# A change to a kernel

A Trainium2 kernel in raw Bass. Each change is traced through the code before it is run; then its result is given, and at the end why.

## The inputs

From the reference program:

~~~python
D_MODEL = 1024
BATCH = 1
SEQ = 512
DEPTH = 2
N_MIXERS = 2
HEAD_DIM = 128
N_MAIN_HEADS = 12
N_MEM_HEADS = 4
N_MEM = 256
INNER = (N_MAIN_HEADS + N_MEM_HEADS) * HEAD_DIM
MAIN_W = N_MAIN_HEADS * HEAD_DIM
MEM_W = N_MEM_HEADS * HEAD_DIM
RET_KEY_DIM = HEAD_DIM // 2
BLOCK_Q = 128
RET_CHUNK = 128
ROPE_BASE = 10000.0
EPS = 1e-6
NEG = -1e30
FOX_IN = 3 * MAIN_W + N_MAIN_HEADS + MEM_W + INNER
RET_IN = 2 * N_MAIN_HEADS * RET_KEY_DIM + MAIN_W + MEM_W + INNER
N_FOX = len(range(0, DEPTH, N_MIXERS))
N_RET = len(range(1, DEPTH, N_MIXERS))
DEPTH_2 = 1
GRID_W = 64
CTX_LEN = 256
D_HYENA = 512
D_GLA = D_MODEL - D_HYENA
GLA_HEADS = 4
GLA_DK = D_GLA // 2
GLA_DV = D_GLA
GLA_HEAD_DK = GLA_DK // GLA_HEADS
GLA_HEAD_DV = GLA_DV // GLA_HEADS
GATE_RANK = 16
GATE_NORMALIZER = 16.0
GLA_CHUNK = 64
SHORT_CONV = 3
FILTER_EMB = 33
FILTER_BANDS = (FILTER_EMB - 1) // 2
FILTER_HIDDEN = 64
FAST_DECAY_PCT = 0.3
SLOW_DECAY_PCT = 1.5
DECAY_TARGET = 1e-2
D_FF = 4 * D_MODEL
def setup_inputs(seed=0):
    out = dict(first_inputs(seed))
    for name, value in second_inputs(seed + 1).items():
        if name != "x":
            out[name + "_2"] = value
    return out
def setup_inputs(seed=0):
    import zlib
    import numpy as np
    out = dict(_drawn_inputs(seed))
    spreads = {}
    factors = {'mem_norm_g': 8.0,
     'ctx_2': 3.322,
     'c_ctx_2': 4.573,
     'conv_b_2': 4.389,
     'gk_w_fwd_2': 3.048,
     'gk_b_fwd_2': 8.0,
     'gk_w_bwd_2': 4.036,
     'gk_b_bwd_2': 8.0,
     'gla_norm_2': 8.0,
     'norm_mlp_2': 3.795}
    for name, (base, spread) in spreads.items():
        noise = np.random.default_rng([zlib.crc32(name.encode()), seed]).standard_normal(out[name].shape)
        drawn = base * np.exp(spread * noise) if base else spread * noise
        out[name] = __import__('jax').numpy.asarray(drawn.astype(out[name].dtype))
    for name, factor in factors.items():
        out[name] = (out[name] * factor).astype(out[name].dtype)
    return out
~~~

## The kernel

This version passes the check below. Parts that the changes do not touch are left out, as marked.

~~~python
import math
from contextlib import ExitStack
import numpy as np
import concourse.bass as bass
from concourse import mybir
ALU = mybir.AluOpType
ACT = mybir.ActivationFunctionType
AX = mybir.AxisListType
F32 = mybir.dt.float32
F32R = mybir.dt.float32r
BF16 = mybir.dt.bfloat16
U32 = mybir.dt.uint32
# ... lines 13 to 117 left out
    def also(self, *name):
        self.marks.at[name] = self, self.n
    def last(self):
        return self, self.n
# ... lines 122 to 124 left out
    def wait_ge(self, *marks):
        for m in marks:
            if m and self.seen.get(m[0], 0) < m[1]:
                self.seen[m[0]] = m[1]
                self.eng.wait_ge(m[0].sem, m[1])
class Tally:
    def wait_ge(self, *a):
        pass
    def then_inc(self, *a):
        pass
# ... lines 135 to 187 left out
def build(nc, a, out, stack):
    done = Marks()
# ... lines 190 to 196 left out
    by_pe, by_dve, by_act, by_pool = (signal(n) for n in ("tensor_done", "vector_done", "scalar_done", "gpsimd_done"))
# ... lines 198 to 217 left out
    vm = [at("vm0", [128, 2, T], 112), at("vm1", [128, 2, T], 160)]
# ... lines 219 to 240 left out
    ACC = at("ACC", [128, T], C0 + 24)
    ACC2 = at("ACC2", [128, T], C0 + 22)
    MX = at("MX", [128, 8, 256], 148)
# ... lines 244 to 250 left out
    Sc, PT = at("Sc", [128, 1280], C0 + 16), at("PT", [128, 1280], C0 + 21)
# ... lines 252 to 261 left out
    PT2 = [PT, at("PTodd", [128, 1280], 156)]
# ... lines 263 to 349 left out
    def temp(*name):
        return (T1, T2)[turns[name] % 2]
    def temp_free(*name):
        return done("temp", turns[name] - 2) if turns[name] > 2 else None
    def tensor(pe):
# ... lines 355 to 370 left out
        def features(tag, xh, xl, kts, first, last, banks, u, hi=nothing, lo=nothing, by_k=False, hooks=None, kh=0, keep=False):
# ... lines 372 to 465 left out
        def scales(tag, acc, n):
            pe.wait_ge(done("squared", tag), done("ones"), *free[6])
# ... lines 468 to 474 left out
        def mem_keys(l, j, b, beside=None):
            for kh in range(2):
                u = feed.take()
                w = halves_of(u, 4)
                for nt in range(2):
                    o, c = bank[b][:, 256 * nt:256 * nt + 256], slice(128 * nt, 128 * nt + 128)
                    for k in range(4):
                        kk = 4 * kh + k
                        s0 = kh == 0 and k == 0
                        pe.wait_ge(done("high", u), done("h", "mem", kk), *(free[b] if s0 else ()))
                        mm(o, w[0][:, k, c], MH[:, kk, :], s0 and nt == 0, False)
                        pe.wait_ge(done("l", "mem", kk))
# ... lines 487 to 495 left out
        def mem_values(l, j, b):
            for kh in range(2):
                tokens(("vm", l, j), MH, ML, 2, kh, (b,), feed.take(), lambda k: done("l", "mem", k))
# ... lines 499 to 516 left out
        def mem_attend(l, h):
            pe.wait_ge(done("kept", ("vm", l, h // 2), 0), *free[5])
            for j in range(2):
                pe.wait_ge(done("m pt", l, h, j))
                e = mm(bank[5], vm[l][:, j, 128 * h:128 * h + 128], PT[:, T * j:T * j + T], j == 0, j == 1)
# ... lines 522 to 533 left out
        scales("mem", ACC2, 256)
# ... lines 535 to 585 left out
        def fox_attend(h):
# ... lines 587 to 594 left out
            mm(bank[5][:, 384:T], Vt[:, 3, c], PT[:, 896:1024], False, False)
# ... lines 596 to 678 left out
        def ret_sum(h):
            pe.wait_ge(done("r squared", h), done("ones"), *free[6])
# ... lines 681 to 736 left out
        pe.wait_ge(done("squared", "x2"), *free[6])
        mm(bank[6], ones[:, :], ACC[:, :], True, True).then_inc(*by_pe("sum", "x2"))
        free[6] = (done("sum kept", "x2"),)
        pe.wait_ge(done("squared", "x2 gf"), *free[7])
        mm(bank[7], ones[:, :], ACC2[:, :], True, True).then_inc(*by_pe("sum", "x2 gf"))
# ... lines 742 to 773 left out
        pe.wait_ge(done("squared", "ctx"), *free[4])
# ... lines 775 to 898 left out
        def gla_sum(i, banks):
            for h in range(2):
                k = 4 + 2 * i + h
                pe.wait_ge(done("g squared", i, h), *free[banks[h]])
# ... lines 903 to 949 left out
        def first_scale():
            pe.wait_ge(done("squared", "x3"), *free[6])
            mm(bank[6], ones[:, :], ACC[:, :], True, False)
            pe.wait_ge(done("last square", "x3"))
            mm(bank[6], ones[:, :], temp("last", "x3")[:, :], False, True).then_inc(*by_pe("sum", "x3"))
            by_pe.also("temp", turns["last", "x3"])
# ... lines 956 to 1013 left out
        for src, mark, last in ((ACC, done("squared", "x5"), False), (temp("last", "x5"), None, True)):
            pe.wait_ge(mark)
            for t in range(4):
                if last:
                    pe.wait_ge(done("last square half", t // 2))
# ... lines 1019 to 1027 left out
    def vector(dve):
        eng = dve.eng
        tt, ts = eng.tensor_tensor, eng.tensor_scalar
# ... lines 1031 to 1035 left out
        def turn(*name):
            count[0] += 1
            turns[name] = count[0]
            return temp(*name)
        def temp_used(*name):
            by_dve.also("temp", turns[name])
# ... lines 1042 to 1085 left out
        def add_square(tag, k, n, first=False, last=False, acc=ACC, free=None):
            q = turn("square", tag, k)
            dve.wait_ge(done("square", tag, k), free if first else now["acc", tag])
            if first:
                i = eng.tensor_copy(acc[:, 0:n], q[:, 0:n])
            else:
                i = tt(acc[:, 0:n], acc[:, 0:n], q[:, 0:n], ALU.add)
            i.then_inc(*by_dve())
            now["acc", tag] = by_dve.last()
            temp_used("square", tag, k)
            if last:
                by_dve.also("squared", tag)
        def scaled_low(tag, k, src, g, xh, xl):
            dve.wait_ge(done("h", tag, k))
            stt(xl[:, k, :], src[:, k, :], g, xh[:, k, :].bitcast(F32), ALU.mult, ALU.subtract).then_inc(*by_dve("l", tag, k))
        def store_q(tag, j, scale, rx):
            dve.wait_ge(done("unit", tag, j), done("scale", rx), now["q read"])
            stt(Qt[:, j, :], bank[j], -QSCALE, scale[:, :], ALU.mult, ALU.mult).then_inc(*by_dve("q", tag, j))
            by_dve.also("kept", tag, j)
        def gate_in(tag, j, dst, scale, rx):
            t = turn("gate", tag, j)
            dve.wait_ge(done("unit", tag, j), done("scale", rx), now["z read"])
            tt(dst, bank[j], scale[:, :], ALU.mult).then_inc(*by_dve("kept", tag, j))
            dve.wait_ge(done("tanh", tag, j))
            stt(dst, t[:, :], 1.0, dst, ALU.add, ALU.mult).then_inc(*by_dve("gated", tag, j))
            temp_used("gate", tag, j)
        def gate_plain(tag, j, b, dst):
            t = turn("gate", tag, j)
            dve.wait_ge(done("tanh", tag, j), *wide)
            stt(dst, t[:, :], 1.0, bank[b], ALU.add, ALU.mult).then_inc(*by_dve("gated", tag, j))
            by_dve.also("kept", tag, j)
            temp_used("gate", tag, j)
        def mem_begin(l, h):
            for i in (1, 3):
                dve.wait_ge(done("m scored", l, h, i))
                dve.wait_ge(now["nmx free"])
                eng.tensor_reduce(nmx[:, i - 1:i + 1], bank[2 + i // 2].rearrange("p (i m) -> p i m", i=2), AX.X,
                                  ALU.min).then_inc(*by_dve("m least", l, h))
            now["q read"] = done("m scored", l, h, 3)
            now["nmx free"] = done("m exp", l, h, 3)
        def mem_end(l, h):
            dve.wait_ge(done("m exp", l, h, 3))
            eng.reciprocal(rs[:, 0:4], sm[:, 0:4]).then_inc(*by_dve("m recip", l, h))
            dve.wait_ge(by_dve.last())
            for i in range(4):
                ts(S4[:, i, :], S4[:, i, :], rs[:, i:i + 1], None, ALU.mult).then_inc(*by_dve())
            by_dve.also("m probs", l, h)
        def mem_scores(l, h):
            mem_begin(l, h)
            mem_end(l, h)
        def mem_turn(l, h):
            dve.wait_ge(done("m turned", l, h, 1), now["pt read"])
            eng.tensor_copy(PT[:, T:2 * T], bank[7]).then_inc(*by_dve("m pt", l, h, 1))
        def finish(l, tile, out, gate, gated, b):
            t = turn("out", l, tile)
            dve.wait_ge(out, gated)
            dve.wait_ge(temp_free("out", l, tile))
            stt(t[:, :], bank[b], 0.5, gate, ALU.mult, ALU.mult).then_inc(*by_dve("z used", l, tile))
            now["z read"] = by_dve.last()
            if low_by_dve(l, tile):
                dve.wait_ge(done("h", "o", l, tile), now["z read"])
                tt(OL[:, tile, :], t[:, :], OH[:, tile, :].bitcast(F32), ALU.subtract).then_inc(*by_dve("l", "o", l, tile))
                temp_used("out", l, tile)
        def mem_attend(l, h):
            now["pt read"] = done("m out", l, h)
            tag = ("zm", 2 * l + h // 2)
            finish(l, 12 + h, done("m out", l, h), Zt[:, h % 2, :], done("gated", tag, h % 2), 5)
        def mem_keep(l, j, b):
            dve.wait_ge(done("unit", ("km", l, j), 0), done("scale", "mem"))
            tt(km[l][:, 2 * j:2 * j + 2, :], bank[b].rearrange("p (n t) -> p n t", n=2),
               RM[:, 0:1, :].to_broadcast([128, 2, 256]), ALU.mult).then_inc(*by_dve("kept", ("km", l, j), 0))
        eng.memset(eps[:, 0:1], 1e-6).then_inc(*by_dve())
        eng.memset(one, 1.0).then_inc(*by_dve("eps"))
        eng.memset(Z0[:, :], 0.0).then_inc(*by_dve("zeros"))
        feed.split_next()
        for k in range(8):
            scaled_low("x0", k, X, P("g0", k), HH, HL)
        dve.wait_ge(done("consts"))
        eng.tensor_copy(onesr[:, :], onesf[:, :]).then_inc(*by_dve("ones"))
        feed.split_next()
        feed.take()
        for k in range(8):
            add_square("x0", k, T, k == 0, k == 7)
# ... lines 1169 to 1176 stand in the diff
        feed.unit()
        dve.wait_ge(done("unit", "forget", 0), done("scale", "x0"))
        tt(CT[:, :], bank[4], R[:, :], ALU.mult).then_inc(*by_dve("kept", "forget", 0))
        dve.wait_ge(done("gate abs"))
        ts(CT[:, :], CT[:, :], P("bf"), 0.0, ALU.add, ALU.min).then_inc(*by_dve("gate min"))
        gate_min = by_dve.last()
        mem_keep(0, 0, 2)
        mem_keep(0, 1, 3)
        for n, d in (("c", small["sc"]), ("cc", small["scc"])):
            dve.wait_ge(done("silu", n))
            ts(d[:, :], d[:, :], 1.0, 0.5, ALU.add, ALU.mult).then_inc(*by_dve())
            dve.wait_ge(by_dve.last())
            tt(d[:, :], d[:, :], P(n, 0, 8), ALU.mult).then_inc(*by_dve())
            silu.append(by_dve.last())
        eng.tensor_copy(mask[:, :], maskf[:, :]).then_inc(*by_dve("masks"))
        feed.unit()
        for j in range(2):
            gate_in(("zm", 0), j, Zt[:, j, :], R, "x0")
        mem_begin(0, 0)
        feed.unit()
        mem_end(0, 0)
        dve.wait_ge(done("gate log"), gate_min)
        tt(CB[:, :], CT[:, :], CB[:, :], ALU.subtract).then_inc(*by_dve())
        dve.wait_ge(by_dve.last())
        eng.tensor_tensor_scan(CT[:, :], ones[:, 0:1].to_broadcast([128, T]), CB[:, :], 0.0, ALU.mult,
                               ALU.add).then_inc(*by_dve("gates summed"))
        feed.unit()
        mem_turn(0, 0)
        mem_scores(0, 1)
        feed.unit()
        mem_keep(1, 0, 6)
        mem_attend(0, 0)
        feed.unit()
        for j in range(2):
            store_q(("qm", 1), j, R, "x0")
        mem_turn(0, 1)
        mem_scores(0, 2)
        feed.unit()
        mem_keep(1, 1, 6)
        mem_attend(0, 1)
        feed.unit()
        feed.unit()
        for j in range(2):
            gate_in(("zm", 1), j, Zt[:, j, :], R, "x0")
        mem_turn(0, 2)
        mem_scores(0, 3)
        feed.unit()
        mem_attend(0, 2)
        dve.wait_ge(done("gates turned"))
        eng.tensor_copy(cq, bank[6].rearrange("p (i c) -> p i c", i=4)[:, :, 0:12]).then_inc(*by_dve("cq"))
        ts(CT[:, :], CT[:, :], -1.0, None, ALU.mult).then_inc(*by_dve("sums"))
        def fox_begin(h):
            for i in (3, 2, 0, 1):
                b, n = BK_Q[i], 128 * (i + 1)
                s = Sc[:, OFF_S[i]:OFF_S[i] + n]
                dve.wait_ge(done("f scored", h, 0 if i == 2 else i), done("cb", h), done("cq"), now["s read"])
                o = OFF_Q[i]
                if i:
                    stt(s[:, 0:n - 128], bank[b][:, o:o + n - 128], cq[:, i, h:h + 1], CB[:, 0:n - 128], ALU.subtract,
                        ALU.subtract).then_inc(*by_dve())
                dve.wait_ge(done("masked", h))
                stt(s[:, n - 128:n], bank[b][:, o + n - 128:o + n], cq[:, i, h:h + 1], CM[:, n - 128:n], ALU.subtract,
                    ALU.subtract).then_inc(*by_dve("f shifted", h, i))
                dve.wait_ge(by_dve.last(), now["nmx free"])
                eng.tensor_reduce(nmx[:, i:i + 1], s, AX.X, ALU.min).then_inc(*by_dve("f least", h, i))
            now["nmx free"] = done("f exp", h, 1)
            now["q read"] = done("f scored", h, 1)
        def fox_end(h):
            dve.wait_ge(done("f exp", h, 1))
            eng.reciprocal(rs[:, 0:4], sm[:, 0:4]).then_inc(*by_dve("f recip", h))
            dve.wait_ge(by_dve.last())
            for i in (3, 2, 0, 1):
                s = Sc[:, OFF_S[i]:OFF_S[i] + 128 * (i + 1)]
                ts(s, s, rs[:, i:i + 1], None, ALU.mult).then_inc(*by_dve())
            by_dve.also("f probs", h)
        def fox_scores(h):
            fox_begin(h)
            fox_end(h)
        def fox_turn(h):
            dve.wait_ge(now["pt read"])
# ... lines 1257 to 1298 left out
        def project_out(l, steps):
# ... lines 1300 to 1307 left out
            def squares(t):
                add_square(tag, t, T, t == 0, t == 7, free=free)
                if l == 1:
                    add_square("x2 gf", t, T, t == 0, t == 7, ACC2)
# ... lines 1312 to 1353 left out
        def rotate(p):
            read = done("r scored", p - 1, 2, 1) if p else done("m scored", 1, 3, 3)
            t = turn("rotate q", p)
            dve.wait_ge(done("kept", ("rqk", p), 0), turned, temp_free("rotate q", p))
# ... lines 1358 to 1365 left out
            dve.wait_ge(temp_free("rotate k", p))
# ... lines 1367 to 1397 left out
        def ret_square(h):
            dve.wait_ge(done("r square", h))
            tt(OL[:, h, :], SQ[:, :], OH[:, h, :].bitcast(F32), ALU.subtract).then_inc(*by_dve("r squared", h))
# ... lines 1401 to 1435 left out
        def filter_taps(t):
# ... lines 1437 to 1447 left out
            for d in range(2):
                add_square("taps", (t, d), T, t + d == 0, False, EN)
# ... lines 1450 to 1485 left out
        def normed(tag, src, gain, scale, n, bias, xh, xl):
            def low(k):
                t = temp("normed", tag, k)
# ... lines 1489 to 1492 left out
            for k in range(8):
                t = turn("normed", tag, k)
                dve.wait_ge(temp_free("normed", tag, k))
# ... lines 1496 to 1502 left out
        dve.wait_ge(done("scale", "x2"), temp_free("second scale"))
# ... lines 1504 to 1548 left out
        for k in range(8):
            add_square("ctx", k, 256, k == 0, k == 7, free=done("sum", "x2"))
# ... lines 1551 to 1673 left out
        def gla_square(i, h):
            k, t = 4 + 2 * i + h, turn("g square", i, h)
            dve.wait_ge(done("g square", i, h))
            tt(YL[:, k, :], t[:, :], YH[:, k, :].bitcast(F32), ALU.subtract).then_inc(*by_dve("g squared", i, h))
            temp_used("g square", i, h)
        def gla_norm(i, h, banks):
# ... lines 1680 to 1684 left out
            dve.wait_ge(by_dve.last(), temp_free("g out", i, h))
            stt(t[:, :], bank[4 + h], 0.5, RH[h][:, :], ALU.mult, ALU.mult).then_inc(*by_dve("g out", i, h))
        def gla_low(i, h):
            k, t = 4 + 2 * i + h, temp("g out", i, h)
# ... lines 1689 to 1744 left out
        def out2_keep(n):
            for j in range(2):
# ... lines 1747 to 1751 left out
                else:
                    add_square("x3", t, T, t == 0, t == 6, free=done("sum", "ctx"))
# ... lines 1754 to 1784 left out
        def square(g, k, t):
# ... lines 1786 to 1828 left out
        def up(u):
# ... lines 1830 to 1839 left out
            for j in range(2):
                k = 2 * (u % 2) + j
                t = turn("hidden", g, k)
                square(g, k, t)
                if made[0] % 3 == 0:
                    temp_used("hidden", g, k)
            if u == 1:
                for j in range(2):
                    square(g, j, E[j])
                x_whole(0)
        def down(g, n):
            for j in range(2):
# ... lines 1852 to 1863 left out
                if g == 7:
                    add_square("x5", t, T, t == 0, t == 6, free=done("sum", "x3"))
# ... lines 1866 to 1879 left out
    def scalar(act):
# ... lines 1881 to 1903 left out
        def square(tag, k, src, n, *marks, scale=1.0):
            q = temp("square", tag, k)
            act.wait_ge(*marks, temp_free("square", tag, k))
            fn(q[:, 0:n], src, ACT.Square, scale=scale).then_inc(*by_act("square", tag, k))
        def last_square(tag, src, mark):
            q = temp("last", tag)
            act.wait_ge(mark, temp_free("last", tag))
            fn(q[:, :], src, ACT.Square).then_inc(*by_act("last square", tag))
# ... lines 1912 to 1928 left out
        def tanh_kept(tag, j, dst):
            t = temp("gate", tag, j)
            act.wait_ge(done("kept", tag, j), temp_free("gate", tag, j))
            fn(t[:, :], dst, ACT.Tanh, scale=0.5).then_inc(*by_act("tanh", tag, j))
        def tanh_bank(tag, j, b):
            t = temp("gate", tag, j)
            act.wait_ge(done("unit", tag, j), temp_free("gate", tag, j))
# ... lines 1936 to 1942 left out
        def mem_turn(l, h):
            act.wait_ge(done("m turned", l, h, 0), now["pt read"])
            copy(PT[:, 0:T], bank[4]).then_inc(*by_act("m pt", l, h, 0))
            now["s read"] = done("m turned", l, h, 1)
        def finish(l, tile):
            t = temp("out", l, tile)
# ... lines 1949 to 1953 left out
        def mem_values(l, j, b):
            feed.unit()
            act.wait_ge(done("unit", ("vm", l, j), 0), done("scale col", "mem"))
            for t in range(2):
                fn(vm[l][:, t, 256 * j:256 * j + 256], bank[b][:, 256 * t:256 * t + 256], ACT.Copy,
                   scale=rcol[:, t:t + 1]).then_inc(*by_act("kept", ("vm", l, j), 0))
# ... lines 1960 to 1964 left out
        for k in range(8):
            square("x0", k, X[:, k, :], T, done("x in", k // 2))
        for k in range(8):
            scaled_high("mem", k, MX, P("gm", k), MH, done("mem in", k // 4))
# ... lines 1969 to 1971 left out
        scales("mem", 256, RM[:, 0, :], 0)
# ... lines 1973 to 2010 left out
        def fox_turn(h):
# ... lines 2012 to 2015 left out
            copy(PT[:, 896:1024], bank[3][:, 384:512]).then_inc(*by_act("f pt", h, 3))
# ... lines 2017 to 2053 left out
        def project_out(l, steps):
            tag = ("x1", "x2")[l]
            def squares(n, j):
                t, m = 2 * n + j, done("kept", ("out", l, n), j)
                square(tag, t, X[:, t, :], T, m, now["pt read"])
                if l == 1:
                    square("x2 gf", t, X[:, t, :], T, m, scale=P("gf", t))
# ... lines 2061 to 2094 left out
        def ret_square(h):
# ... lines 2096 to 2098 left out
            copy(OH[:, h, :], SQ[:, :]).then_inc(*by_act("r square", h))
            now["sq free"] = done("r squared", h)
# ... lines 2101 to 2148 left out
        def filter_taps(t):
            act.wait_ge(done("del"), done("decayed", t - 1, 1) if t else done("layer", 2))
            fn(FZ[:, :], DEL[:, :], ACT.Exp, scale=P("nt", t)).then_inc(*by_act("window", t))
            for d, y in enumerate((FA, A1)):
                square("taps", (t, d), y[:, :], T, done("taps made", t))
# ... lines 2154 to 2184 left out
        def normed_high(tag, n, bias, xh):
            for k in range(8):
                t = temp("normed", tag, k)
# ... lines 2188 to 2192 left out
        fn(R2[:, :], temp("second scale")[:, :], ACT.Ln, scale=1.0 / 1024, bias=eps[:, 0:1]).then_inc(*by_act())
        by_act.also("temp", turns["second scale",])
# ... lines 2195 to 2205 left out
        for half in range(2):
# ... lines 2207 to 2215 left out
            for j in range(2):
                c = 2 * half + j
                conv(("hv", half), j, j, 8 + c, temp("conv", c)[:, :], temp_free("conv", c))
        for k in range(8):
            square("ctx", k, CX[:, k, :], 256, done("cx"))
# ... lines 2221 to 2237 left out
        def hyena_out(c):
            t = temp("hyena", c)
            act.wait_ge(done("inverse", c), done("filter scale"), temp_free("hyena", c))
# ... lines 2241 to 2254 left out
        def both_gates(d):
            tiles = [temp("decay", d, n) for n in range(2)] + [T3]
            for n, b in enumerate((2, 3, 7)):
                act.wait_ge(done("gate", d, n), temp_free("decay", d, n) if n < 2 else done("lg", 0, 2) if d else None)
# ... lines 2259 to 2293 left out
        def gla_square(i, h):
            k, t = 4 + 2 * i + h, temp("g square", i, h)
            act.wait_ge(done("across", 1) if i else done("within", 0, 1, h), temp_free("g square", i, h))
            fn(t[:, :], bank[4 + h], ACT.Square).then_inc(*by_act())
            act.wait_ge(by_act.last())
            copy(YH[:, k, :], t[:, :]).then_inc(*by_act("g square", i, h))
# ... lines 2300 to 2306 left out
        def gla_norm(i, h):
            k, t = 4 + 2 * i + h, temp("g out", i, h)
# ... lines 2309 to 2344 left out
        def out2_keep(n):
            for j in range(2):
# ... lines 2347 to 2349 left out
                else:
                    square("x3", t, X[:, t, :], T, m)
# ... lines 2352 to 2379 left out
        def up(u):
            feed.unit()
            g = u // 2
            if u >= SEVEN:
                act.wait_ge(done("seven", u, 1, 0), done("kept", ("up", u - 1), 0) if u > SEVEN else done("x sums", 1))
                copy(PS[:, 0, :], bank[2][:, 256:512]).then_inc(*by_act("first product", u))
                for j in (1, 0):
                    k = 2 * (u % 2) + j
                    act.wait_ge(done("seven summed", u, j), temp_free("hidden", g, k))
                    fn(temp("hidden", g, k)[:, :].rearrange("p (a c) -> p a c", a=2), of_seven(j), ACT.Relu).then_inc(*by_act("relu", g, k))
                for k in (2 * (u % 2) + 1, 2 * (u % 2)):
                    high(g, k, temp("hidden", g, k))
                return
            if u > 1:
                x_sums_high(u - 2)
            for j in range(2):
                k = 2 * (u % 2) + j
                t = temp("hidden", g, k)
                act.wait_ge(done("unit", ("up", u), j), temp_free("hidden", g, k))
                fn(t[:, :], bank[j + (2 if u == 1 else 4)], ACT.Relu).then_inc(*by_act("relu", g, k))
                by_act.also("kept", ("up", u), j)
                high(g, k, t)
            if u == 1:
                for j in range(2):
                    high(g, j, E[j])
        def down(g, n):
            if (g, n) == (7, 0):
                fn(sm[:, 0:1], one, ACT.Sqrt).then_inc(*by_act())
            feed.take()
            for j in range(2):
                t, m = 2 * n + j, done("kept", ("down", g, n), j)
                if g == 7 and t == 7:
                    q = temp("last", "x5")
                    act.wait_ge(temp_free("last", "x5"))
                    for h in range(2):
                        c = slice(256 * h, 256 * h + 256)
                        act.wait_ge(done("last tile", h))
                        fn(q[:, c], X[:, t, c], ACT.Square).then_inc(*by_act("last square half", h))
                elif g == 7:
                    square("x5", t, X[:, t, :], T, m)
                if g == 7:
                    act.wait_ge(m, done("seven", 15, 1, 3))
                    fn(XG[:, t, :], X[:, t, :], ACT.Copy, scale=P("gfin", t)).then_inc(*by_act("weighted", t))
        for step in FF[1:]:
            (up if step[0] == "up" else down)(*step[1:])
        act.wait_ge(done("sum col", "x5"))
        fn(col[:, 0:4], bank[6][:, 0:4], ACT.Sqrt, scale=1.0 / 1024, bias=eps[:, 0:1]).then_inc(*by_act("root"))
        by_act.also("sums read")
        act.wait_ge(done("root inverse"))
        for half in range(2):
            for t in (0, 2):
                act.wait_ge(done("turned out", t, half))
                fn(XT[:, t, 512 * half:512 * half + 512], bank[END_BANKS[half][t]], ACT.Copy,
                   scale=col[:, 4 + t:5 + t]).then_inc(*by_act("final", t, half))
    def gpsimd(pool):
        tt = pool.eng.tensor_tensor
        def split(i, u):
            if u not in DVE_LOW and u not in S_AT:
                q = u % NW
                pool.wait_ge(done("high", u))
                if PLAN[i][0] == "g":
                    w = gate_columns(u)
                    tt(w[:, :, 32:64], gate_rows(i), w[:, :, 0:32].bitcast(F32), ALU.subtract).then_inc(*by_pool("low", u))
                    by_pool.also("raw free", i)
                    return
                tt(wl[:, q, :], raw[:, i % NRAW, :], wh[:, q, :].bitcast(F32), ALU.subtract).then_inc(*by_pool("low", u))
                by_pool.also("raw free", i)
            if PLAN[i][0] == "s":
                v = S_AT[u]
                pool.wait_ge(done("sums high", u))
                tt(SL_[:, v % NS, :], WS[:, v % 2, :], SH_[:, v % NS, :].bitcast(F32), ALU.subtract).then_inc(*by_pool("sums low", u))
        feed = Feed(split)
        def finish(l, tile):
            if not low_by_dve(l, tile):
                t = temp("out", l, tile)
                pool.wait_ge(done("h", "o", l, tile), done("z used", l, tile))
                tt(OL[:, tile, :], t[:, :], OH[:, tile, :].bitcast(F32), ALU.subtract).then_inc(*by_pool("l", "o", l, tile))
                by_pool.also("temp", turns["out", l, tile])
        def units(n):
            for _ in range(n):
                feed.unit()
        feed.split_next()
        feed.split_next()
# ... lines 2463 to 2471 stand in the diff
        finish(0, 13)
        units(3)
        finish(0, 14)
        def mask_sums(h):
            pool.wait_ge(done("cb", h), done("masks"), done("f shifted", h - 1, 1) if h else done("sums kept"))
            tt(CM[:, :].rearrange("p (i m) -> p i m", i=4), CB[:, :].rearrange("p (i m) -> p i m", i=4),
               mask[:, :].rearrange("p (i m) -> p i m", i=1).to_broadcast([128, 4, 128]), ALU.add).then_inc(*by_pool("masked", h))
        mask_sums(0)
        for p in range(6):
            units(1)
            for j in range(2):
                pool.wait_ge(done("k high", p, j), done("kept", ("fk", p), j))
                tt(KL[:, j, :], Kt[:, j, :], KH[:, j, :].bitcast(F32), ALU.subtract).then_inc(*by_pool("k low", p, j))
            units(1)
            for j in range(2):
                pool.wait_ge(done("q high", p, j), done("kept", ("fq", p), j))
                tt(QL[:, j, :], Qt[:, j, :], QH[:, j, :].bitcast(F32), ALU.subtract).then_inc(*by_pool("q low", p, j))
            finish(0, 2 * p - 1 if p else 15)
            mask_sums(2 * p + 1)
            units(2)
            finish(0, 2 * p)
            if p < 5:
                mask_sums(2 * p + 2)
        for i in range(16):
            feed.take()
            if i == 1:
                finish(0, 11)
        units(2)
        feed.unit(lambda: finish(1, 12))
        feed.unit(lambda: finish(1, 13))
        finish(1, 14)
        def weighted_low(h):
            pool.wait_ge(done("r ph", h), done("r pt", h, 2))
            tt(RPL[h % 2][:, :], PT2[h % 2][:, 0:1152], RPH[h % 2][:, :].bitcast(F32), ALU.subtract).then_inc(*by_pool("r pl", h))
        for p in range(6):
            feed.unit((lambda: finish(1, 2 * p - 2)) if p else None)
            if not p:
                finish(1, 15)
            feed.unit()
            if p:
                finish(1, 2 * p - 1)
            feed.unit(lambda: weighted_low(2 * p))
            weighted_low(2 * p + 1)
        for i in range(16):
            feed.take()
            if i < 2:
                finish(1, 10 + i)
        feed.split_next()
        units(5)
        tm = [0]
        def product(ft):
            for n, op in ((2, ALU.add), (3, ALU.add), (0, ALU.subtract), (1, ALU.subtract)):
                y, a, b = Y[:, 4 * ft + n, :], TM[(tm[0] + 1) % 4][:, :], TM[(tm[0] + 2) % 4][:, :]
                tm[0] += 3
                if n % 2:
                    pool.wait_ge(done("times", ft, n, 1))
                    tt(y, y, a, ALU.add).then_inc(*by_pool("y half", ft, n))
                pool.wait_ge(done("times summed", ft, n), done("y half", ft, n))
                tt(y, y, b, op).then_inc(*by_pool("y made", ft, n))
                if ft or n < 2:
                    by_pool.also("y", ft, n)
        product(0)
        units(1)
        feed.split_next()
        product(1)
        units(2)
        for c in (1, 2):
            t = temp("hyena", c)
            pool.wait_ge(done("h", "y", c), done("hyena", c))
            tt(YL[:, c, :], t[:, :], YH[:, c, :].bitcast(F32), ALU.subtract).then_inc(*by_pool("l", "y", c))
            by_pool.also("temp", turns["hyena", c])
        feed.take()
        units(2)
        def gla_scale(i):
            for d in range(2):
                x = EM[EM_TURN["decays", i, d]]
                pool.wait_ge(done("em", i, d), done("kept", ("gk", 0), i))
                tt(KI[i][d][:, :], kT[:, i, :], x[:, :], ALU.mult).then_inc(*by_pool("ki", i, d))
        def zero_scores(i, mark):
            pool.wait_ge(mark)
            for d in range(2):
                for h in range(2):
                    pool.eng.memset(AT[i][d][h][:, :], 0.0).then_inc(*by_pool("zeroed", i))
# ... lines 2555 to 2565 left out
        def low(g, k, t):
            made[0] += 1
            if made[0] % 3 or g >= SEVEN // 2:
                pool.wait_ge(done("h", "f", g, k), done("f", g, k))
                tt(FLO[g % 2][:, k, :], t[:, :], FHI[g % 2][:, k, :].bitcast(F32), ALU.subtract).then_inc(*by_pool("l", "f", g, k))
                return True
        def up(u):
            feed.unit()
            g = u // 2
            for k in (1, 0) if u >= SEVEN else (0, 1):
                k += 2 * (u % 2)
                if low(g, k, temp("hidden", g, k)):
                    by_pool.also("temp", turns["hidden", g, k])
# ... lines 2579 to 2586 left out
    def sync(sp):
# ... lines 2588 to 2605 left out
        for i in range(2):
            dma(MX[:, 4 * i:4 * i + 4, :], a["memT"][:, 4 * i:4 * i + 4, :]).then_inc(*mem_in[i]("mem in", i))
# ... lines 2608 to 2719 left out
    done.complete = True
# ... lines 2721 to 2773 left out
def layout(x):
# ... lines 2775 to 2828 left out
    arrays = dict(fw=fw, fo=fo, gkw=gkw, ctxT=turned(n["ctx_2"]), wst=wst, par=par, xT=turned(n["x"]), memT=turned(n["mem"]), **constants())
# ... lines 2830 to 2842 left out
~~~

## The check

Each version is built for the chip and then run in the instruction-level simulator with its race detector on. The run must end, and the outputs must be finite and agree with the reference within bounds. A version can fail by a data race, a semaphore race, a deadlock, NaN or inf, wrong values, a read of memory that it has not written, or a refusal by the build. The simulator fills memory that was never written with NaN and refuses most reads of bytes that still belong to an earlier tile.

## Change 1, to the kernel above

~~~diff
--- before.py
+++ after.py
@@ -1169,8 +1169,6 @@
         for k in range(8):
             scaled_low("mem", k, MX, P("gm", k), MH, ML)
         feed.unit()
-        for k in range(8):
-            add_square("mem", k, 256, k == 0, k == 7, ACC2)
         feed.unit()
         for j in range(2):
             store_q(("qm", 0), j, R, "x0")
@@ -2463,9 +2461,13 @@
         feed.take()
         units(1)
         for k in range(8):
-            q = temp("square", "mem", k)
-            pool.wait_ge(done("mem in", k // 4), temp_free("square", "mem", k))
-            tt(q[:, 0:256], MX[:, k, :], MX[:, k, :], ALU.mult).then_inc(*by_pool("square", "mem", k))
+            q = vm[1][:, k % 2, 0:256] if k else ACC2[:, 0:256]
+            pool.wait_ge(done("mem in", k // 4), done("l", "mem", 7), by_pool.last() if k else None)
+            tt(q, MX[:, k, :], MX[:, k, :], ALU.mult).then_inc(*by_pool())
+            if k:
+                pool.wait_ge(by_pool.last())
+                tt(ACC2[:, 0:256], ACC2[:, 0:256], q, ALU.add).then_inc(*by_pool())
+        by_pool.also("squared", "mem")
         units(6)
         finish(0, 12)
         units(2)
~~~

### Trace

1. Hunk one (vector): the eight `add_square("mem", k, 256, ..., ACC2)` calls go. With them go eight `turn` numbers for T1/T2, the waits on `done("square", "mem", k)`, the DVE writes of ACC2[:, 0:256], and the DVE mark `("squared", "mem")`. Hunk two (gpsimd): squares of MX now land in ACC2 (k=0) or `vm[1][:, k % 2, 0:256]`. Pool adds them into ACC2, waiting on `("mem in", k//4)`, `("l", "mem", 7)` and its own marks. `by_pool.also("squared", "mem")` gives the mark.

2. Removed turns. x0 takes turns 1 to 8; mem took 9 to 16. The first `gate_in(("zm", 0), 0, ...)` now takes 9 instead of 17. `(T1, T2)[turns[name] % 2]` keeps every later tile, since eight is even. `temp_free` for turn 9 is `done("temp", 7)`, set by `temp_used("square", "x0", 6)` inside `add_square`. Turn 10 finds 8 the same way. No printed line still looks up `turns["square", "mem", k]`, because the Pool loop that did so is replaced.

3. Pool loop by hand. k=0: q = ACC2[:, 0:256]; the wait list ends in None, which `if m and ...` skips; MX[:, 0]² is written and counted n. k=1: waits `("mem in", 0)` and n, writes vm[1][:, 1, 0:256] as n+1, waits n+1, adds into ACC2 as n+2. k=2: waits n+2, writes vm[1][:, 0], n+3, then n+4. k=4 switches to `("mem in", 1)`. k=7: vm[1][:, 1], its square n+13, its add n+14. The Trainium skill's GPSIMD page says consecutive Pool instructions are no barrier between cores; here each read after a write has `pool.wait_ge(by_pool.last())` in front of it, so nothing rests on queue order. A slot is rewritten only after the add that read it.

4. Is the mark placed right? `by_pool.also` after the loop names n+14, the last add. `scales("mem", ACC2, 256)` on PE waits `done("squared", tag)` before reading ACC2. All 256 columns are written by the k=0 store, so PE reads no unwritten column.

5. Legality: MX, vm[1] and ACC2 are SBUF, so Pool's lack of a PSUM port does not matter. Shapes are [128, 256] throughout. `vm` and ACC2 are declared in the same bare form as MX. The in-place add is element for element.

6. Does `done("l", "mem", 7)` make a cycle? `scaled_low("mem", 7, ...)` stands on DVE directly after the x0 adds and needs `("h", "mem", 7)` from ScalarE. ScalarE's `scaled_high` follows the x0 squares and needs `mem in`. The printed predecessors need none of the new Pool products. ScalarE's `scales("mem", ...)` comes after `scaled_high`, so its wait for the sum follows the mark `("h", "mem", 7)` that `scaled_low` needs. Before, "squared" also followed both the l-mem instructions (DVE order) and this Pool place; the dependency shape is unchanged. Lines 1969 to 1971 are unseen. No cycle shows.

7. Later writers of ACC2: ACC2[:, 0:256] is C0+22 to C0+23, inside PT (C0+21 to C0+26). The first printed PT write is `mem_turn(0, 0)`, after `m turned`, after scores built from km, and `mem_keep` waits `done("scale", "mem")`. That scale follows PE's read of ACC2. The chain orders it.

8. vm[1] spans 160 to 164 KiB. Its real writer, `mem_values`, waits `done("scale col", "mem")`, which comes from the completed sum, so after every Pool access to the scratch. PTodd (156 to 161) overlaps, but belongs to the layer-one heads. Whether anything unprinted lives at 160 to 164 early, such as a staged constant, is in omitted lines.

9. MX readers: DVE no longer waits for Pool's squares, so could a DVE write into 148 to 156 overtake them? Before scale "mem", DVE writes Qt and CT; Qt's and CT's addresses are left out. No printed buffer other than MX starts in 148 to 156. The ScalarE and DVE reads of MX are read against read.

10. Arithmetic: squares and sums run in fp32, in the same k order; the result should agree within rounding.

11. Weighing: self-ordering on Pool, the mark, turn parity and reuse of ACC2 all close. The riskiest access is the write of vm[1] as scratch; against its later owner it is closed by `act.wait_ge(done("unit", ("vm", l, j), 0), done("scale col", "mem"))`. The remaining doubt is a hidden early tenant at 160 KiB or a hidden reuse of MX. The forecast is a pass.

Verdict before the run: it passes the check (chance of passing: 80 in 100).

### Result

The version passed the check. It also gave the right result on a Trainium2 chip.

## Why change 1 passed

A near version read memory that it had not written, or went out of bounds:

~~~text
RuntimeError: Attempt to read data for sbuf tensor ACC2_88 (id: 45) accessed memory that's potentially conflicting with
  - PT_101 (line 196, 
~~~

From that version to this one:

~~~diff
--- before.py
+++ after.py
@@ -2462,5 +2462,5 @@
         units(1)
         for k in range(8):
-            q = PT[:, 256 * (k % 2):256 * (k % 2) + 256] if k else ACC2[:, 0:256]
+            q = vm[1][:, k % 2, 0:256] if k else ACC2[:, 0:256]
             pool.wait_ge(done("mem in", k // 4), done("l", "mem", 7), by_pool.last() if k else None)
             tt(q, MX[:, k, :], MX[:, k, :], ALU.mult).then_inc(*by_pool())
~~~

The easiest place to break was the choice of scratch for the squares, since buffers here are placed by hand and may overlap. `ACC2` starts at `C0 + 22` and `PT` at `C0 + 21`, where its 1280 fp32 columns take 5 KiB per partition. So `PT[:, 256:512]` lies exactly on `ACC2[:, 0:256]`, at `C0 + 22` to `C0 + 23`.

The near version used `PT[:, 256 * (k % 2):256 * (k % 2) + 256]`. At k=1 its square overwrote the running sum, and the add that followed read `ACC2` where the bytes now belonged to `PT`. The message names just that pair: a read of `ACC2_88` against `PT_101`.

The passing line, `q = vm[1][:, k % 2, 0:256] if k else ACC2[:, 0:256]`, moves the scratch to 160 to 164 KiB, away from `MX` (148 to 156) and, as the pass shows since the value of `C0` is not printed, from the sum. `pool.wait_ge(by_pool.last())` stands before each add, and the next square waits for the preceding add. `by_pool.also("squared", "mem")` marks the last add, which TensorE awaits before reading the sum. The real values of `vm[1]` are written only after `done("scale col", "mem")`.

The deciding rule, that the simulator refuses most reads of bytes another buffer has since written, comes from the check's description and the message; the overlap comes from the code.

The trace in hindsight. Steps 3, 4 and 8 decided it: the ordering on Pool, the mark on the last add, and `vm[1]` as scratch until its owner writes. Step 7 recounts correctly, `ACC2[:, 0:256]` at `C0+22` to `C0+23` inside `PT`, the very overlap that broke the near version, though it was used there only for later writers. Steps 2, 6, 8 and 9 rested partly on left-out lines: the turn counter's start, the rest of `scales`, early tenants of 160 to 164 KiB, the addresses of `Qt` and `CT`, and the value of `C0`, without which step 9 could not place `ACC`, `ACC2`, `Sc` and `PT` outside 148 to 156. The simulator pass settles the doubts of steps 8 and 9 for its race detector; the chip run adds a right result there, without proving every ordering.

To carry over. When an accumulation gets a new scratch buffer among hand-placed buffers, compute the byte range of each scratch slot against the accumulator, the source and the scratch's later owner, and check that a wait separates each write from the read that follows.
